# A change to a kernel

A Trainium2 kernel in raw Bass. Each change is traced through the code before it is run; then its result is given, and at the end why.

## The inputs

From the reference program:

~~~python
D_MODEL = 1024
BATCH = 1
SEQ = 1024
DEPTH = 1
CHUNK = 64
Q_BLOCK = 128
PLE_DIM = 256
D_FF = 4 * D_MODEL
EPS = 1e-6
GLA_HEADS = 4
GLA_DK = D_MODEL // 16
GLA_DV = D_MODEL // 8
GLA_GATE_RANK = 16
GLA_TAU = 16.0
GLA_WIDTH = GLA_HEADS * GLA_DV
MLA_HEADS = 8
MLA_NOPE = 64
MLA_ROPE = 32
MLA_V = 64
MLA_QK = MLA_NOPE + MLA_ROPE
MLA_Q_RANK = 256
MLA_KV_RANK = 128
MLA_WIDTH = MLA_HEADS * MLA_V
ROPE_THETA = 10000.0
D_MIX = GLA_WIDTH + MLA_WIDTH
IN_SPLITS = (GLA_HEADS * GLA_DK, GLA_HEADS * GLA_DK, GLA_WIDTH, GLA_GATE_RANK,
             GLA_WIDTH, MLA_Q_RANK, MLA_KV_RANK, MLA_ROPE)
D_IN = (GLA_HEADS * GLA_DK * 2 + GLA_WIDTH * 2 + GLA_GATE_RANK
        + MLA_Q_RANK + MLA_KV_RANK + MLA_ROPE)
CTX_LEN = 256
GRID_W = 64
N_MIXERS = 3
N_ATTN = (DEPTH + 2) // N_MIXERS
N_FNET = (DEPTH + 1) // N_MIXERS
N_RWKV = DEPTH // N_MIXERS
NORM_EPS = 1e-6
DA_HEADS = 8
DA_HEAD_DIM = D_MODEL // DA_HEADS // 2
ROPE_BASE = 10000.0
SUBLN_EPS = 1e-5
FN_GROUPS = 8
def setup_inputs(seed=0):
    out = dict(first_inputs(seed))
    for name, value in second_inputs(seed + 1).items():
        if name != "x":
            out[name + "_2"] = value
    return out
def setup_inputs(seed=0):
    import zlib
    import numpy as np
    out = dict(_drawn_inputs(seed))
    spreads = {}
    factors = {'gla_gate_b': 3.049,
     'mla_q_norm': 7.237,
     'mla_kv_norm': 3.843,
     'qk_norm_q': 6.832,
     'qk_norm_k': 6.745,
     'ple_norm': 4.795,
     'b_ple_gate': 4.874,
     'ctx_2': 8.0,
     'c_ctx_2': 7.507,
     'norm_gain_2': 8.0,
     'ada_b_2': 8.0,
     'final_gain_2': 7.722,
     'da_lam_q_2': 8.0,
     'da_lam_k_2': 8.0,
     'da_subln_gain_2': 22.15}
    for name, (base, spread) in spreads.items():
        noise = np.random.default_rng([zlib.crc32(name.encode()), seed]).standard_normal(out[name].shape)
        drawn = base * np.exp(spread * noise) if base else spread * noise
        out[name] = jnp.asarray(drawn.astype(out[name].dtype))
    for name, factor in factors.items():
        out[name] = (out[name] * factor).astype(out[name].dtype)
    return out
~~~

## The kernel

This version passes the check below. Parts that the changes do not touch are left out, as marked.

~~~python
from contextlib import ExitStack
import concourse.bass as bass
from concourse import mybir
F32 = mybir.dt.float32
F32R = mybir.dt.float32r
I32 = mybir.dt.int32
ALU = mybir.AluOpType
ACT = mybir.ActivationFunctionType
AX = mybir.AxisListType
P = 128
S = 1024
D = 1024
TT = S // P
KT = D // P
NCOL = 512
HALVES = S // NCOL
CTX = 256
CT = CTX // P
EPS = 1e-6
GH, GDK, GDV, GR = 4, 64, 128, 16
MH, MNOPE, MROPE, MV, MQK = 8, 64, 32, 64, 96
MQR, MKVR = 256, 128
DH, DD = 8, 64
D_FF = 4096
LAMBDA_INIT = 0.2
SLOTS = 4
RING = 4
class Tiles:
    def __init__(self):
        self.halves = [None, None]
    def __getitem__(self, at):
        rows, k, cols = at
        half, i = divmod(k, KT // 2)
        return self.halves[half][rows, i, cols]
class Chip:
# ... lines 36 to 40 left out
    def sb(self, name, shape, dt=F32, ctx=None, side=None):
        return (ctx or self.ctx).enter_context(self.nc.sbuf_tensor(name, shape, dt, side=side))
    def hold_x(self, name, ctx, halves=(0, 1)):
        for i in halves:
            self.Xhi.halves[i] = self.sb(f"{name}_hi{i}", [P, KT // 2, S], F32R, ctx)
            self.Xlo.halves[i] = self.sb(f"{name}_lo{i}", [P, KT // 2, S], F32R, ctx)
    def hold_latent(self, ctx):
        self.q_hi, self.q_lo, self.k_hi, self.k_lo = (
            self.sb(f"ma_{x}", [rows, 2, S], F32R, ctx) for x, rows in (("q_hi", MQK), ("q_lo", MQK + 1),
                                                                      ("k_hi", MQK + 1), ("k_lo", MQK)))
        self.qk_loaded = [self.sem(f"ma_qk_loaded{i}", ctx) for i in range(2)]
    def load_latent(self, sp, d, h):
        for place, src in ((self.q_hi[:, h % 2], d["mqk_hi"][0, h]), (self.k_hi[0:MQK, h % 2], d["mqk_hi"][1, h]),
                           (self.k_lo[:, h % 2], d["mqk_lo"][1, h]), (self.q_lo[0:MQK, h % 2], d["mqk_lo"][0, h])):
            sp.dma_start(place.bitcast(F32), src).then_inc(self.qk_loaded[h % 2], 16)
    def place_differential(self):
        keys = S + CTX
        with ExitStack() as ctx:
            sb = lambda name, shape, dt=F32: self.sb("da_" + name, shape, dt, ctx)
            sb("sums_place", [P, DH * TT, 2])
            prob, aT_lo = sb("prob", [P, 4, 2, keys]), sb("aT_lo", [P, 2, keys // P, 2 * P], F32R)
            low_score, inv, ratio = sb("low_score", [P, DH * TT, 2]), sb("inv", [P, DH * TT]), sb("ratio", [P, DH * TT])
            lam_in, lam_prod = sb("lam_in", [P, 2, 2, DD]), sb("lam_prod", [P, 2, DD])
# ... lines 64 to 88 stand in the diff
            sp.dma_start(place[:].bitcast(F32), src).then_inc(signal, 16)
    def banks(self, name, ctx, n=8):
        return [ctx.enter_context(self.nc.psum_tensor(f"{name}{i}", [P, NCOL], F32)) for i in range(n)]
    def sem(self, name, ctx):
        s = self.nc.alloc_semaphore(name)
        self.used.append(s)
        return s
    def renew_semaphores(self):
# ... lines 97 to 112 left out
    c.sums = c.sb("sums", [P, TT])
# ... lines 114 to 128 left out
class Weights:
    def __init__(self, chip, name, ctx, groups, done=None):
# ... lines 131 to 133 left out
        self.hi = c.sb(f"{name}_w_hi", [P, 2, KT, NCOL], F32R, ctx=ctx)
        self.lo = c.sb(f"{name}_w_lo", [P, 2, KT, NCOL], F32R, ctx=ctx)
# ... lines 136 to 140 left out
        self.chunks = [(g, k, ap) for g, aps in enumerate(groups) for k, ap in enumerate(aps)]
# ... lines 142 to 149 left out
        at = 0
# ... lines 151 to 154 left out
    def _loads(self, n):
        return sum(len(ap) if isinstance(ap, list) else 1 for m, (_, _, ap) in enumerate(self.chunks[:n + 1])
# ... lines 157 to 160 left out
    def split_hi(self, act, n):
# ... lines 162 to 166 left out
        self.nc.scalar.activation(self.hi[:, g % 2, k, 0:w], self.stage[:, n % SLOTS, 0:w], ACT.Copy)\
# ... lines 168 to 171 left out
    def split_lo_chunk(self, pool, n):
# ... lines 173 to 175 left out
        self.nc.gpsimd.tensor_tensor(self.lo[:, g % 2, k, 0:w], self.stage[:, n % SLOTS, 0:w],
                                     self.hi[:, g % 2, k, 0:w].bitcast(F32), ALU.subtract)\
# ... lines 178 to 181 left out
def product(nc, out, terms, cols, last_inc=None, ready=None):
    n = 0
    total = 3 * len(terms)
    for t, ((ah, al), (bh, bl)) in enumerate(terms):
# ... lines 186 to 193 left out
class GlaFirst:
# ... lines 195 to 198 left out
    def __init__(self, chip, ctx):
        c = chip
        self.c, self.nc = c, c.nc
        sb = lambda n, s, dt=F32: c.sb("gf_" + n, s, dt, ctx=ctx, side="right")
# ... lines 203 to 206 left out
        self.glowT = sb("glowT", [GR, S])
# ... lines 208 to 220 left out
        (self.loaded, self.qk_loaded, self.reset_ready, self.gl_turned, self.gl_ready, self.pre_ready, self.mag_ready,
         self.low_ready, self.ln_ready, self.b_ready, self.diff_ready, self.exp_ready, self.q_used, self.k_used,
         self.act_done, self.dve_done, self.cond_loaded, self.cond_zero, self.cond_ready) = (
            sem(x) for x in ("loaded", "qk_loaded", "reset_ready", "gl_turned", "gl_ready", "pre_ready", "mag_ready",
                             "low_ready", "ln_ready", "b_ready", "diff_ready", "exp_ready", "q_used", "k_used",
                             "act_done", "dve_done", "cond_loaded", "cond_zero", "cond_ready"))
    def difference(self, slot, block_len, ref, sign=1):
# ... lines 228 to 230 left out
        return self.nc.vector.tensor_tensor(o, bb, rr, ALU.subtract) if sign > 0 else \
            self.nc.vector.tensor_tensor(o, rr, bb, ALU.subtract)
# ... lines 233 to 247 left out
    def logarithm(self, act, bank):
# ... lines 249 to 251 left out
        self.nc.scalar.activation(self.mag[:], self.mag[:], ACT.Exp, scale=-1.0).then_inc(self.act_done, 1)
        act.wait_ge(self.act_done, 1)
        self.nc.scalar.activation(self.mag[:], self.mag[:], ACT.Ln, bias=1.0).then_inc(self.ln_ready, 1)
    def level(self, act, i):
# ... lines 256 to 261 left out
        self.nc.scalar.activation(self.expo[:, i % 2], self.diff[:, i % 2], ACT.Exp, scale=-1.0 / self.TAU)\
            .then_inc(self.exp_ready, 1)
    def both_signs(self, act):
# ... lines 265 to 269 left out
        self.nc.scalar.activation(self.expn[:], self.diff[:, 1], ACT.Exp, scale=-1.0 / self.TAU).then_inc(self.exp_ready, 1)
    def across(self, act):
        act.wait_ge(self.q_used, 3)
        act.wait_ge(self.k_used, 3)
        self.nc.scalar.activation(self.expo[:, 0], self.b[:], ACT.Exp, scale=1.0 / self.TAU).then_inc(self.exp_ready, 1)
# ... lines 275 to 278 left out
    def decayed_query(self, dve, i, need, src):
        dve.wait_ge(self.exp_ready, need)
        self.nc.vector.tensor_tensor(self.qs[:, i], self.q[:, 0], src, ALU.mult).then_inc(self.q_used, 1)
    def decayed_key(self, pool, i, need, src):
        pool.wait_ge(self.exp_ready, need)
        self.nc.gpsimd.tensor_tensor(self.ks[:, i], self.k[:, 0], src, ALU.mult).then_inc(self.k_used, 1)
    def running_sum(self, dve, bank):
# ... lines 286 to 291 left out
        nc.vector.tensor_tensor(self.low[:], self.low[:], self.mag[:], ALU.subtract).then_inc(self.dve_done, 1)
# ... lines 293 to 315 left out
def project_and_prepare(nc, chip, a, d, first):
# ... lines 317 to 345 left out
    with ExitStack() as ctx:
        sb = lambda n, s, dt=F32: c.sb("pp_" + n, s, dt, ctx=ctx)
# ... lines 348 to 350 left out
        at = TT * ZW
# ... lines 352 to 355 left out
        with ExitStack() as early:
            rows = c.sb("pp_rows", [P, 4, D], ctx=early)
# ... lines 358 to 377 left out
        v_lo = sb("v_lo", [P, MH, MV], F32R)
# ... lines 379 to 381 left out
        v_hi = sb("v_hi", [P, MH, MV], F32R)
# ... lines 383 to 392 left out
        z_loaded = [sem(f"z_loaded{i}") for i in range(SLOTS)]
# ... lines 394 to 444 left out
        def _(sp):
            def load_z(k):
# ... lines 447 to 449 left out
                sp.dma_start(stage[:, k % SLOTS, 0:GR], w_in[r, g_low:g_r]).then_inc(z_loaded[k % SLOTS], 16)
                sp.dma_start(stage[:, k % SLOTS, GR:ZW], w_in[r, c_q:c_q + ZW - GR]).then_inc(z_loaded[k % SLOTS], 16)
# ... lines 452 to 455 left out
            def load_x(t):
                if t >= 4:
                    sp.wait_ge(x_scaled, t - 3)
                sp.dma_start(rows[:, t % 4], a["x"][0, t * P:(t + 1) * P, :]).then_inc(x_loaded[t], 16)
# ... lines 460 to 474 left out
            for n, place in enumerate(u_rows):
                load_x(4 + n)
                sp.dma_start(w_f[:, n, 0:place.shape[1]], place).then_inc(u_loaded[n], 16)
# ... lines 478 to 486 left out
            def store_values(t):
                sp.wait_ge(v_lo_ready, t + 1)
                sp.dma_start(d["mv_hi"][:, t].rearrange("h p v -> p h v"), v_hi[:].bitcast(F32)).then_inc(v_out, 16)
                sp.dma_start(d["mv_lo"][:, t].rearrange("h p v -> p h v"), v_lo[:].bitcast(F32)).then_inc(v_out, 16)
# ... lines 491 to 497 left out
            for s in range(STEPS + 1):
# ... lines 499 to 513 left out
                if s == LOAD_FIRST:
# ... lines 515 to 518 left out
                    for place, at in ((first.q, 0), (first.k, 2)):
                        sp.dma_start(place, d["gqk"][at:at + 2, :, 0:NCOL].rearrange("k p s -> p k s"))\
                            .then_inc(first.qk_loaded, 16)
            sp.wait_ge(norm_gains_loaded, 64)
            sp.wait_ge(first.qk_loaded, 32)
            first.latent_stored = (q_out, 64 * TT), (v_out, 32 * TT)
        @block.gpsimd
        def _(pool):
# ... lines 527 to 586 left out
            pool.wait_ge(first.qk_loaded, 32)
# ... lines 588 to 594 left out
        def _(act):
            def split_hi(g, k):
                raw, arrived, count = staged(g, k)
                act.wait_ge(arrived, count)
# ... lines 599 to 604 left out
            def store(n):
                _, held, place = result(n)
                act.wait_ge(copied, n + 1)
                act.dma_start(place, held).then_inc(stored[n % RING], 16)
# ... lines 609 to 738 left out
        def _(dve):
# ... lines 740 to 752 left out
            def latents_low(t):
                dve.wait_ge(c_hi, 3 * t + 3)
                for j in range(3):
                    nc.vector.scalar_tensor_tensor(
                        out=cT_lo[:, t % 2, j, :], in0=c_bank[:, j * P:(j + 1) * P], scalar=gc[:, j:j + 1],
                        in1=cT_hi[:, t % 2, j, :].bitcast(F32), op0=ALU.mult, op1=ALU.subtract).then_inc(c_lo, 1)
# ... lines 759 to 780 left out
            def sums_of(t):
                b = t % 2
                dve.wait_ge(squares, 4 * t + 2)
                nc.vector.tensor_reduce(out=ssh[:, b, 0], in_=junk[:, 0:768].rearrange("p (h n) -> p h n", h=MH),
                                        op=ALU.add, axis=AX.X).then_inc(dve_step, 1)
# ... lines 786 to 814 left out
            def rope(t, q):
# ... lines 816 to 827 left out
                nc.vector.tensor_tensor(x1, rop[:, b, 0], rop[:, b, 1], ALU.subtract).then_inc(roped, 1)
                nc.vector.tensor_tensor(x2, rop[:, b, 2], rop[:, b, 3], ALU.add).then_inc(roped, 1)
            def low(t, m):
                q, g = divmod(m, 2)
                dve.wait_ge(hi_ready, 4 * t + m + 1)
                nc.vector.tensor_tensor(qk_lo[:, q, 4 * g:4 * g + 4, :],
                                        head_bank(t, m)[0:MQK].rearrange("p (h n) -> p h n", h=4),
                                        qk_hi[:, q, 4 * g:4 * g + 4, :].bitcast(F32), ALU.subtract).then_inc(lo_ready, 1)
# ... lines 836 to 839 left out
            def x_low(t, b):
                dve.wait_ge(x_hi_ready, 2 * t + b + 1)
                nc.vector.tensor_tensor(c.Xlo.halves[b][:, :, tok_of(t)],
                                        x_bank(t, b)[:].rearrange("p (j n) -> p j n", j=4),
                                        c.Xhi.halves[b][:, :, tok_of(t)].bitcast(F32), ALU.subtract).then_inc(x_lo_ready, 1)
# ... lines 845 to 865 left out
            for t in range(TT + 1):
# ... lines 867 to 883 left out
                if t == TT - 1:
                    dve.wait_ge(first.qk_loaded, 32)
# ... lines 886 to 1004 left out
def gated_linear_attention(nc, chip, a, d, first):
# ... lines 1006 to 1014 left out
    with ExitStack() as ctx:
        sb = lambda n, s, dt=F32: c.sb("gla_" + n, s, dt, ctx=ctx)
# ... lines 1017 to 1035 left out
        on = sb("on", [P, 2, CH, 2 * GDV])
# ... lines 1037 to 1047 left out
        qk_loaded = [first.qk_loaded, sem("qk_loaded1")]
# ... lines 1049 to 1053 left out
        scored, st_ready, st_used = sem("scored"), sem("st_ready"), sem("st_used")
# ... lines 1055 to 1073 left out
        def _(sp):
            def load_tokens(place, name, part, signal):
                t = parts[part]
                sp.dma_start(place[:, t], d[name][t].rearrange("t p n -> p t n")).then_inc(signal[part], 16)
# ... lines 1078 to 1084 left out
            for stored, count in first.latent_stored:
                sp.wait_ge(stored, count)
            def load_second():
                sp.dma_start(q[1][:], d["gqk"][0:2, :, second].rearrange("k p s -> p k s")).then_inc(qk_loaded[1], 16)
                sp.dma_start(k[1][:], d["gqk"][2:4, :, second].rearrange("k p s -> p k s")).then_inc(qk_loaded[1], 16)
# ... lines 1090 to 1115 left out
        def _(pool):
# ... lines 1117 to 1122 left out
            def prep(u, part):
                h, p = UNITS[u]
                kk = k[h][:, p]
                pool.wait_ge(qk_loaded[h], 32)
                if u >= 2 and part == 1:
                    pool.wait_ge(st_used, 2 * CH * (u - 1))
                for need, src, dst in ((), ((1, expo[:, 0], 0), (2, expo[:, 1], 1)), ((3, expo[:, 0], 2), (5, expn[:], 3)),
                                       ((7, expo[:, 1], 4),))[part]:
                    pool.wait_ge(exp_ready, 7 * u + need)
                    nc.gpsimd.tensor_tensor(ks[u % 2][:, dst], kk, src, ALU.mult).then_inc(k_used, 1)
# ... lines 1133 to 1143 left out
        def _(act):
# ... lines 1145 to 1187 left out
            def keys(n):
# ... lines 1189 to 1225 left out
        def _(dve):
# ... lines 1227 to 1280 left out
            def advance(n):
# ... lines 1282 to 1285 left out
                for hd in range(2):
                    rows, cols = slice(64 * hd, 64 * hd + 64), slice(GDV * hd, GDV * (hd + 1))
# ... lines 1288 to 1294 left out
                nc.vector.tensor_reduce(out=o_ss[:], in_=o_sq[:].rearrange("p (h n) -> p h n", h=2), op=ALU.add,
                                        axis=AX.X).then_inc(o_summed, 1)
# ... lines 1297 to 1324 left out
            nc.vector.tensor_reduce(out=pick[:], in_=c.ident[:].rearrange("p (j c) -> p c j", c=32)[:, 0:2, :], op=ALU.add,
                                    axis=AX.X).then_inc(pick_ready, 1)
# ... lines 1327 to 1349 left out
        def _(pe):
# ... lines 1351 to 1358 left out
            def scores(n):
                u, i = divmod(n, CH)
                par = u % 2
                tok = slice(i * P, (i + 1) * P)
# ... lines 1363 to 1370 left out
                for lv, at, n_s, ahead, n_t in BLOCKS:
                    at_s, at_t = i * P + at, i * P + at + ahead
                    for hd in range(2):
                        rows = slice(64 * hd, 64 * hd + 64)
# ... lines 1375 to 1377 left out
                        if (lv, at, n_s, ahead, n_t) == BLOCKS[-1]:
                            last.then_inc(scored, 1)
            def outputs(n):
# ... lines 1381 to 1383 left out
                tok = slice(i * P, (i + 1) * P)
# ... lines 1385 to 1396 left out
                nc.tensor.matmul(ob[:, 0:2 * GDV], qs[par][:, NQ, tok], state[:, p], start=True, stop=True,
                                 skip_group_check=True)
                for hd in range(2):
                    m = 2 * n + hd
                    pe.wait_ge(st_ready, m + 1)
                    last = nc.tensor.matmul(ob[:, GDV * hd:GDV * (hd + 1)], st[:, m % 4],
                                            vv[:, GDV * hd:GDV * (hd + 1)], start=False, stop=True,
                                            skip_group_check=True)
# ... lines 1405 to 1418 left out
            def modulate(g):
# ... lines 1420 to 1422 left out
                for half in range(2):
                    m = 2 * g + half
                    pe.wait_ge(ada_w_loaded[m % 4], 16 * (m // 4 + 1))
                    for j in range(KT // 2):
                        last = nc.tensor.matmul(banks[7][32 * j:32 * j + 32, :], cond[:, half * (KT // 2) + j, :],
                                                ada_w[:, m % 4, j], start=(half == 0), stop=(half == 1),
                                                skip_group_check=True)
# ... lines 1430 to 1451 left out
def latent_attention(nc, chip, a, d):
    c = chip
    HEADS_OUT = GH * GDV // P
    QT = S // P
# ... lines 1456 to 1475 left out
        for base, place, keys in ((W, 0, QT - r), (0, QT - r, r + 2)):
# ... lines 1477 to 1481 left out
    with ExitStack() as ctx:
        sb = lambda n, s, dt=F32: c.sb("ma_" + n, s, dt, ctx=ctx)
        sem = lambda n: c.sem("ma_" + n, ctx)
        sb("qk_place", [P, 4, 2, S])
        q_hi, q_lo, k_hi, k_lo, qk_loaded = c.q_hi, c.q_lo, c.k_hi, c.k_lo, c.qk_loaded
# ... lines 1487 to 1490 left out
        low_score, sums, inv = (sb(x, [P, U, 2]) for x in ("low_score", "sums", "inv"))
# ... lines 1492 to 1497 left out
        mask_ready, mask_copied, scored, low_score_ready, exp_ready = (
            sem(x) for x in ("mask_ready", "mask_copied", "scored", "low_score_ready", "exp_ready"))
# ... lines 1500 to 1515 left out
        def _(sp):
            for h in range(MH):
                if h >= 2:
                    sp.wait_ge(scored, 2 * PER * (h - 1))
# ... lines 1520 to 1523 left out
                for place, src in ((v[:, h % 2, :, 0], d["mv_hi"][h].rearrange("t p v -> p t v")),
                                   (v[:, h % 2, :, 1], d["mv_lo"][h].rearrange("t p v -> p t v"))):
                    sp.dma_start(place.bitcast(F32), src).then_inc(v_loaded[h % 2], 16)
                if h == 1:
                    sp.dma_start(c.H[:], a["x"][0].rearrange("(t p) n -> p t n", p=P)).then_inc(x_loaded, 16)
            for i in range(2):
                for place, at in ((c.mod_bias[:, i], 0), (mod_scale[:, i], D)):
                    sp.dma_start(place, d["mod_row"][i, at:at + D].rearrange("(k p) -> p k", p=P)).then_inc(mod_loaded, 16)
            sp.wait_ge(x_loaded, 16)
        @block.gpsimd
        def _(pool):
# ... lines 1535 to 1547 left out
            def low_out(g):
# ... lines 1549 to 1551 left out
                nc.gpsimd.tensor_tensor(place_of(c.Xlo, g), o_sum[x].rearrange("p (a n) -> p a n", n=W),
                                        place_of(c.Xhi, g).bitcast(F32), ALU.subtract).then_inc(o_lo, 1)
# ... lines 1554 to 1559 left out
        def _(pe):
            pe.wait_ge(mask_copied, 2)
            def score(u, z):
                h = u // PER
                s = h % 2
                qt, blocks, _ = parts(u)[z]
                if u == PER and z == 0:
                    pe.wait_ge(mask_copied, 4)
                if u % PER == 0 and z == 0:
                    pe.wait_ge(qk_loaded[s], 64 * (h // 2 + 1))
# ... lines 1570 to 1574 left out
                keys = blocks * P
                tile = score_tile(u, z)
                for at in range(0, keys, NCOL):
                    end = min(at + NCOL, keys)
# ... lines 1579 to 1586 left out
                last.then_inc(scored, 1)
# ... lines 1588 to 1598 left out
            def values(n):
# ... lines 1600 to 1610 left out
                for cols, j, place, skip, low, first in (todo[cut:] if half else todo[:cut]):
# ... lines 1612 to 1614 left out
                    else:
                        last = nc.tensor.matmul(o_bank[:, cols], v[:, s, j].rearrange("p a v -> p (a v)"),
                                                pT_hi[:, g % 2, place, skip:W], start=first, stop=True,
                                                skip_group_check=True)
# ... lines 1619 to 1634 left out
        def _(act):
# ... lines 1636 to 1649 left out
            def high(u, i):
                m = CHUNKS * u + i
                _, blocks, place, b = chunk(u, i)
# ... lines 1653 to 1682 left out
        def _(dve):
            def row_min(u, z):
                blocks = parts(u)[z][1]
                dve.wait_ge(scored, 2 * u + z + 1)
                nc.vector.tensor_reduce(out=low_score[:, u, z:z + 1], in_=score_tile(u, z)[:, 0:blocks * P], op=ALU.min,
                                        axis=AX.X).then_inc(low_score_ready, 1)
# ... lines 1689 to 1691 left out
            def low(u, i):
                m = CHUNKS * u + i
                _, blocks, place, b = chunk(u, i)
                where = (slice(None), u // 2 % 2, slice(place, place + blocks), slice(b * P, (b + 1) * P))
                dve.wait_ge(hi_ready, m + 1)
                nc.vector.tensor_tensor(pT_lo[where],
                                        turn_bank[m % 2][:, 0:blocks * P].rearrange("p (j q) -> p j q", q=P),
                                        pT_hi[where].bitcast(F32), ALU.subtract).then_inc(lo_ready, 1)
# ... lines 1700 to 1722 left out
def residual_to_differential(nc, chip, a, d):
# ... lines 1724 to 1767 left out
    with ExitStack() as ctx:
        sb = lambda n, s, dt=F32: c.sb("rm_" + n, s, dt, ctx=ctx)
        sem = lambda n: c.sem("rm_" + n, ctx)
        with ExitStack() as early:
            h_hi, h_lo = (c.sb(f"rm_h_{x}", [P, FT, S], F32R, ctx=early) for x in ("hi", "lo"))
# ... lines 1773 to 1777 left out
        ctx_hi, ctx_lo = (c.sb(f"ctx_{x}", [P, KT, CTX], F32R, ctx=ctx) for x in ("hi", "lo"))
# ... lines 1779 to 1820 left out
        c.z_loaded, c.v_loaded = [[dsem(f"{x}{i}") for i in range(2)] for x in ("z_loaded", "v_loaded")]
        block = ctx.enter_context(nc.Block())
        def rows(n):
# ... lines 1824 to 1877 left out
        def _(sp):
            def load(n):
                if n >= SLOTS:
                    sp.wait_ge(w_lo_ready, n - SLOTS + 1)
                sp.dma_start(stage[:, n % SLOTS], rows(n)).then_inc(loaded[n % SLOTS], 16)
# ... lines 1883 to 1911 left out
            def store(n):
                p, kind, f, at = outs[n]
                i = n % 2
                for part, t in enumerate((out_hi, out_lo)[:1 + has_low[n]]):
# ... lines 1916 to 1918 left out
                    if kind == "v":
                        held = held.rearrange("p (h n) -> p h n", h=4)
                        place = d[("dv_hi", "dv_lo")[part]][h:h + 4, :, at, :].rearrange("h p n -> p h n")
                    elif kind == "q":
                        place = d["dq"][h, part, :, columns(n)]
                    elif kind == "z":
                        place = d["dz"][h, :, columns(n)]
                    else:
                        place = d[("dk_hi", "dk_lo")[part]][h].rearrange("z p s -> (z p) s")[:, columns(n)]
                    sp.dma_start(place, held).then_inc(stored[i], 16)
# ... lines 1929 to 1956 left out
        c.dp_stored = [(stored[i], 16 * sum(1 + has_low[m] for m in range(i, N, 2))) for i in range(2)]
        @block.gpsimd
        def _(pool):
            def split_lo(n):
                hi, lo = parts(n)
# ... lines 1962 to 1968 left out
                nc.gpsimd.tensor_tensor(lo, stage[:, n % SLOTS], hi.bitcast(F32), ALU.subtract).then_inc(w_lo_ready, 1)
# ... lines 1970 to 1987 left out
            def shifted_low(t):
                for b in range(2):
                    pool.wait_ge(full_ready, 2 * t + b + 1)
                    hi, lo = ((ctx_hi, ctx_lo) if t >= TT else (c.Xhi.halves[b], c.Xlo.halves[b]))
                    ks = slice(4 * b, 4 * b + 4) if t >= TT else slice(0, 4)
                    tok = tok_of(t - TT if t >= TT else t)
                    nc.gpsimd.tensor_tensor(lo[:, ks, tok], full[b].rearrange("p (k n) -> p k n", n=P),
                                            hi[:, ks, tok].bitcast(F32), ALU.subtract).then_inc(x_lo_ready[2], 1)
# ... lines 1996 to 2018 left out
        def _(act):
            def split(n):
                act.wait_ge(loaded[n % SLOTS], 16 * (n // SLOTS + 1))
                hi, _ = parts(n)
# ... lines 2023 to 2033 left out
                nc.scalar.activation(hi, stage[:, n % SLOTS], ACT.Copy).then_inc(w_hi_ready, 1)
# ... lines 2035 to 2162 left out
        def _(dve):
# ... lines 2164 to 2167 left out
            def x_low(i, t, b):
                dve.wait_ge(x_hi_ready[i], KT * t + 4 * (b + 1))
                for j in range(4):
                    k = 4 * b + j
                    nc.vector.scalar_tensor_tensor(out=c.Xlo[:, k, tok_of(t)], in0=turn_bank[i][b][:, tok_of(j)],
                                                   scalar=c.gains[:, 1 + i, k:k + 1],
                                                   in1=c.Xhi[:, k, tok_of(t)].bitcast(F32), op0=ALU.mult,
                                                   op1=ALU.subtract).then_inc(x_lo_ready[i], 1)
# ... lines 2176 to 2190 left out
            for g in range(G):
                for o in range(UP):
# ... lines 2193 to 2198 left out
                    nc.vector.tensor_tensor(h_lo[:, f, cols_of(h)], act_r[:, n % 2], h_hi[:, f, cols_of(h)].bitcast(F32),
                                            ALU.subtract).then_inc(h_lo_ready, 1)
# ... lines 2201 to 2213 left out
            def pt_low(h):
                dve.wait_ge(pt_hi_ready, PK * (h + 1))
                for k in range(PK):
                    nc.vector.tensor_tensor(pT_lo[:, k, cols_of(h)], pt_bank[k][:], pT_hi[:, k, cols_of(h)].bitcast(F32),
                                            ALU.subtract).then_inc(pt_lo_ready, 1)
# ... lines 2219 to 2276 left out
            def low(n):
                dve.wait_ge(hi_ready, n + 1)
                stored_before(dve, n)
                lo, hi = (t[:, n % 2, 0:width(n)] for t in (out_lo, out_hi))
                if outs[n][1] == "q":
                    nc.vector.scalar_tensor_tensor(out=lo, in0=source(n), scalar=Q_SCALE, in1=hi, op0=ALU.mult,
                                                   op1=ALU.subtract).then_inc(lo_ready, 1)
                else:
                    nc.vector.tensor_tensor(lo, source(n), hi, ALU.subtract).then_inc(lo_ready, 1)
# ... lines 2286 to 2293 left out
        def _(pe):
# ... lines 2295 to 2304 left out
            def by_tile(bank, t, slot, signal, first=None):
                product(nc, bank[:], [((c.Xhi[:, k, tok_of(t)], c.Xlo[:, k, tok_of(t)]),
                                       (w_hi[:, slot, k], w_lo[:, slot, k])) for k in range(KT)], NCOL, signal,
# ... lines 2308 to 2426 left out
                    if n == KT + 2 + 4 * j:
                        turn(2, TT + j)
def differential_attention(nc, chip, a, d):
    c = chip
    K = S + CTX
    KB = K // P
    QT = S // P
    N = DH * QT
# ... lines 2435 to 2447 stand in the diff
        lam_in, lam_prod, o_sb = (c.da[x] for x in ("lam_in", "lam_prod", "o_sb"))
        lam_sum, lam_exp, lam = sb("lam_sum", [P, 2]), sb("lam_exp", [P, 2]), sb("lam", [P, 1])
        scores = [ctx.enter_context(nc.psum_tensor(f"da_scores{i}", [P, 3 * NCOL], F32)) for i in range(2)]
        bank_a, bank_b = c.banks("da_turn", ctx, 2)
        z_loaded, v_loaded = c.z_loaded, c.v_loaded
        qk_loaded = [sem(f"qk_loaded{i}") for i in range(2)]
        lam_loaded, lam_step, lam_summed, lam_exped = (
            sem("lam_loaded"), sem("lam_step"), sem("lam_summed"), sem("lam_exped"))
        scored, low_score_ready, exp_ready = sem("scored"), sem("low_score_ready"), sem("exp_ready")
# ... lines 2457 to 2467 left out
        def _(sp):
            sp.dma_start(lam_in[:, 0], a["da_lam_q_2"].to_broadcast([P, 2, DD])).then_inc(lam_loaded, 16)
            sp.dma_start(lam_in[:, 1], a["da_lam_k_2"].to_broadcast([P, 2, DD])).then_inc(lam_loaded, 16)
            for signal, count in c.dp_stored:
                sp.wait_ge(signal, count)
            c.load_head(sp, d, 1, 0, qk_loaded[1])
            c.load_head(sp, d, 1, 1, qk_loaded[1])
# ... lines 2475 to 2486 stand in the diff
        @block.tensor
        def _(pe):
            def score(n, z):
                h, qt = divmod(n, QT)
# ... lines 2491 to 2505 stand in the diff
                    pe.wait_ge(prob_ready, n + 1)
                    if n >= 3:
                        bank_a_read(pe, n)
                elif i == 2:
                    pe.wait_ge(lo_ready, CHUNKS * n + 2)
                elif n:
                    pe.wait_ge(lo_ready, CHUNKS * n)
# ... lines 2513 to 2516 left out
            def values(n):
                p, half = divmod(n - 2, 2)
                h, pair = divmod(p, QT // 2)
# ... lines 2520 to 2528 left out
                for j in HALF[half]:
                    for x, y in ((v_hi, aT_hi), (v_hi, aT_lo), (v_lo, aT_hi)):
                        last = nc.tensor.matmul(bank_a[:, 0:2 * P], x[s][:, j], y[:, p % 2, j],
                                                start=(j == HALF[half][0] and x is v_hi and y is aT_hi),
                                                stop=(j == HALF[half][-1] and x is v_lo))
                last.then_inc(o_ready, 1)
            for n in STEPS:
# ... lines 2536 to 2538 left out
                if n + 3 < N:
                    score(n + 3, 0)
                if n >= 2:
                    values(n)
                if 0 <= n < N:
                    turn(n, 2)
                if n + 3 < N:
# ... lines 2546 to 2555 stand in the diff
                    act.wait_ge(turned, CHUNKS * (n - BUF + 1))
                nc.scalar.activation(prob[:, n % BUF, z], scores[z][:, 0:K], ACT.Exp, scale=-1.0,
                                     bias=low_score[:, n, z:z + 1], accum_out=sums[:, n, z:z + 1])\
                    .then_inc(exp_ready, 1)
            def high(n, i):
                j, e = 4 * i, min(4 * i + 4, KB)
                act.wait_ge(turned, CHUNKS * n + i + 1)
# ... lines 2563 to 2565 left out
                                     turn_bank(i)[:, 0:(e - j) * P].rearrange("p (j q) -> p j q", q=P),
                                     ACT.Copy).then_inc(hi_ready, 1)
            def out(n):
                p = (n - 2) // 2
                m, i = divmod(p, 2)
                act.wait_ge(o_ready, n - 1)
                if m >= 2 and i == 0:
                    act.wait_ge(o_stored[m % 2], 16 * (m // 2))
# ... lines 2574 to 2584 stand in the diff
                    high(n, 2)
                if n + 3 < N:
                    exp(n + 3, 0)
        @block.gpsimd
        def _(pool):
            for n in range(N):
                pool.wait_ge(ratio_ready, n + 1)
                p0, p1 = prob[:, n % BUF, 0], prob[:, n % BUF, 1]
                nc.gpsimd.tensor_scalar(p1, p1, ratio[:, n:n + 1], 1.0, ALU.mult, ALU.mult).then_inc(rest_scaled, 1)
                pool.wait_ge(rest_scaled, n + 1)
# ... lines 2595 to 2609 stand in the diff
                                        axis=AX.X).then_inc(low_score_ready, 1)
            def weigh(n):
                dve.wait_ge(exp_ready, 2 * n + 2)
                nc.vector.reciprocal(inv[:, n:n + 1], sums[:, n, 1:2]).then_inc(inv_ready, 1)
                dve.wait_ge(inv_ready, n + 1)
                nc.vector.tensor_scalar(ratio[:, n:n + 1], inv[:, n:n + 1], sums[:, n, 0:1], lam[:], ALU.mult, ALU.mult)\
                    .then_inc(ratio_ready, 1)
            def low(n, i):
                j, e = 4 * i, min(4 * i + 4, KB)
                dve.wait_ge(hi_ready, CHUNKS * n + i + 1)
                q = slice((n % 2) * P, (n % 2 + 1) * P)
                nc.vector.tensor_tensor(aT_lo[:, n // 2 % 2, j:e, q],
                                        turn_bank(i)[:, 0:(e - j) * P].rearrange("p (j q) -> p j q", q=P),
                                        aT_hi[:, n // 2 % 2, j:e, q].bitcast(F32), ALU.subtract).then_inc(lo_ready, 1)
            def add(n):
                p = (n - 2) // 2
                m, i = divmod(p, 2)
                o = o_sb[:, m % 2, 2 * i * P:2 * (i + 1) * P]
                dve.wait_ge(o_ready, n - 1)
                dve.wait_ge(o_copied, p + 1)
                nc.vector.tensor_tensor(o, bank_a[:, 0:2 * P], o, ALU.add).then_inc(o_added, 1)
# ... lines 2631 to 2641 stand in the diff
                    add(n)
                if 0 <= n < N:
                    low(n, 2)
def head_norm_project(nc, chip, a, d, out):
    c = chip
    SUB_EPS = 1e-5
    QT2 = TT // HALVES
    weights = a["da_w_out_2"][0]
# ... lines 2650 to 2652 left out
    PACK = 4
    ZS = 4
    with ExitStack() as ctx:
        sb = lambda n, s, dt=F32: c.sb("hp_" + n, s, dt, ctx=ctx)
# ... lines 2657 to 2662 left out
        rows = sb("rows", [PACK, PACK, P])
# ... lines 2664 to 2676 left out
        z_loaded = [sem(f"z_loaded{i}") for i in range(ZS)]
# ... lines 2678 to 2687 left out
        def _(sp):
# ... lines 2689 to 2692 left out
            def load_z(n):
# ... lines 2694 to 2696 left out
                sp.dma_start(z[:, n % ZS], d["dz"][h, :, half * NCOL:(half + 1) * NCOL]).then_inc(z_loaded[n % ZS], 16)
# ... lines 2698 to 2736 left out
        def _(act):
# ... lines 2738 to 2748 left out
            def inverse_root(p):
# ... lines 2750 to 2754 left out
                nc.scalar.activation(rs[:, p % 2], rs[:, p % 2], ACT.Exp, scale=-0.5).then_inc(head_rstd, 1)
            act.preload_act_table_set("natural_log_exp_and_others")
# ... lines 2757 to 2780 left out
        def _(pe):
            def sums(p):
# ... lines 2783 to 2785 left out
                for i in range(PACK):
                    n = PACK * p + i
                    pe.wait_ge(squared, n + 1)
                    nc.tensor.matmul(sum_bank[p % 2][0:PACK, :], band[:, PACK - i:2 * PACK - i], sq[:, n % 2],
                                     start=(i == 0), stop=False, skip_group_check=True).then_inc(summed, 1)
                if p == 0:
                    pe.wait_ge(eps_ready, 1)
                for i in range(QT2):
                    heads = slice(PACK * pack, PACK * (pack + 1))
                    last = nc.tensor.matmul(sum_bank[p % 2][0:PACK, i * P:(i + 1) * P],
                                            eps.rearrange("p (h t) -> p t h", t=TT)[:, half * QT2 + i, heads], c.ident[:],
                                            start=False, stop=True, skip_group_check=True)
                last.then_inc(eps_added, 1)
            def wide(n):
# ... lines 2800 to 2804 left out
                nc.tensor.matmul(wide_bank[n % 2][:], rows[:, n % PACK, :], rs[:, n // PACK % 2], start=True, stop=True)\
                    .then_inc(wide_ready, 1)
            def by_head(half, h):
# ... lines 2808 to 2810 left out
                for i in range(QT2):
                    if half and h == 0:
                        pe.wait_ge(added, QT2 + i + 1)
                    tok = slice((half * QT2 + i) * P, (half * QT2 + i + 1) * P)
                    for m, (x, y) in enumerate(((c.Xhi, w.hi), (c.Xhi, w.lo), (c.Xlo, w.hi))):
                        last = nc.tensor.matmul(banks[i][:], x[:, h, tok], y[:, 0, h], start=(h == 0 and m == 0),
                                                stop=(h == DH - 1 and m == 2), skip_group_check=True)
                    if h == DH - 1:
                        last.then_inc(result_ready, 1)
            def result(half, i):
                n = half * 2 * QT2 + QT2 + i
                pe.wait_ge(added, n - QT2 + 1)
                tok = slice((half * QT2 + i) * P, (half * QT2 + i + 1) * P)
# ... lines 2824 to 2851 left out
        def _(dve):
# ... lines 2853 to 2858 left out
            nc.vector.tensor_scalar(gain[:], gain[:], 1.0 - LAMBDA_INIT, None, ALU.mult).then_inc(gain_ready, 1)
            dve.wait_ge(gain_ready, 1)
            def mix(n):
                dve.wait_ge(squared, n + 1)
                dve.wait_ge(z_loaded[n % ZS], 16 * (n // ZS + 1))
# ... lines 2864 to 2970 left out
def shape_constants():
# ... lines 2972 to 2975 left out
    axis = (f(10000.0) ** (-np.arange(0, 32, 2, dtype=f) / f(32))).astype(f)
# ... lines 2977 to 2988 left out
    for name, array in [(n, inputs[n]) for n in _INS] + list(shape_constants().items()):
        array = np.ascontiguousarray(array)
# ... lines 2991 to 2997 left out
~~~

## The check

Each version is built for the chip and then run in the instruction-level simulator with its race detector on. The run must end, and the outputs must be finite and agree with the reference within bounds. A version can fail by a data race, a semaphore race, a deadlock, NaN or inf, wrong values, a read of memory that it has not written, or a refusal by the build. The simulator fills memory that was never written with NaN and refuses most reads of bytes that still belong to an earlier tile.

## Change 1, to the kernel above

~~~diff
--- before.py
+++ after.py
@@ -64,25 +64,29 @@
             sb("space_a", [P, 256])
             aT_hi = sb("aT_hi", [P, 2, keys // P, 2 * P], F32R)
             o_sb = sb("o_sb", [P, 2, NCOL])
-            sb("space_d", [P, 3584])
+            sb("space_d", [P, 2048])
+            v_lo0 = sb("v_lo0", [P, keys // P, P], F32R)
+            sb("space_f", [P, 256])
             q0 = sb("q0", [P, 2, S], F32R)
             k_hi0, v_hi0 = sb("k_hi0", [P, 2, keys], F32R), sb("v_hi0", [P, keys // P, P], F32R)
             sb("space_b", [P, 256])
             q1, v_hi1 = sb("q1", [P, 2, S], F32R), sb("v_hi1", [P, keys // P, P], F32R)
             sb("space_c", [P, 768])
-            k_lo0, v_lo0 = sb("k_lo0", [P, 2, keys], F32R), sb("v_lo0", [P, keys // P, P], F32R)
-            sb("space_e", [P, 256])
-            k_hi1, k_lo1 = sb("k_hi1", [P, 2, keys], F32R), sb("k_lo1", [P, 2, keys], F32R)
-            v_lo1 = sb("v_lo1", [P, keys // P, P], F32R)
+            k_lo0, twin0 = sb("k_lo0", [P, 2, 3 * CTX], F32R), sb("twin0", [P, 2, S], F32R)
+            sb("space_e", [P, 512])
+            k_hi1, k_lo1 = sb("k_hi1", [P, 2, keys], F32R), sb("k_lo1", [P, 2, 3 * CTX], F32R)
+            twin1, v_lo1 = sb("twin1", [P, 2, S], F32R), sb("v_lo1", [P, keys // P, P], F32R)
         self.da = dict(prob=prob, aT_lo=aT_lo, aT_hi=aT_hi, low_score=low_score, inv=inv, ratio=ratio, lam_in=lam_in,
-                       lam_prod=lam_prod, o_sb=o_sb, q=(q0, q1), k_hi=(k_hi0, k_hi1), k_lo=(k_lo0, k_lo1),
+                       lam_prod=lam_prod, o_sb=o_sb, q=(q0, q1), twin=(twin0, twin1), k_hi=(k_hi0, k_hi1), k_lo=(k_lo0, k_lo1),
                        v_hi=(v_hi0, v_hi1), v_lo=(v_lo0, v_lo1))
     def load_head(self, sp, d, h, z, signal):
-        q, k_hi, k_lo = (self.da[x][h % 2] for x in ("q", "k_hi", "k_lo"))
+        q, twin, k_hi, k_lo = (self.da[x][h % 2] for x in ("q", "twin", "k_hi", "k_lo"))
         hi, lo = d["dk_hi"][h, z], d["dk_lo"][h, z]
         rows = slice(z * DD, (z + 1) * DD)
         for place, src in ((q[0:DD, z], d["dq"][h, 0, rows]), (q[DD:P, z], d["dq"][h, 1, rows]),
-                           (k_hi[0:DD, z], hi), (k_hi[DD:P, z], hi), (k_lo[0:DD, z], lo), (k_lo[DD:P, z], lo)):
+                           (k_hi[0:DD, z], hi), (k_hi[DD:P, z], hi), (twin[DD:P, z], d["dq"][h, 0, rows]),
+                           (k_lo[0:DD, z, 0:NCOL], lo[:, 0:NCOL]), (k_lo[DD:P, z, 0:NCOL], lo[:, NCOL:2 * NCOL]),
+                           (k_lo[0:DD, z, NCOL:], lo[:, 2 * NCOL:])):
             sp.dma_start(place.bitcast(F32), src).then_inc(signal, 16)
     def load_values(self, sp, d, h, signal):
         for place, src in ((self.da["v_hi"][h % 2], d["dv_hi"][h]), (self.da["v_lo"][h % 2], d["dv_lo"][h])):
@@ -2435,13 +2439,15 @@
     CHUNKS = -(-KB // 4)
     BUF = 4
     PIECES = [(at, min(at + NCOL, K)) for at in range(0, K, NCOL)]
+    LOW_PIECES = [(0, 0, 0, NCOL), (1, 0, NCOL, 2 * NCOL), (0, NCOL, 2 * NCOL, K)]
+    LOADS = 8
     STEPS = range(-3, N + 2)
     HALF = (range(0, KB // 2), range(KB // 2, KB))
     with ExitStack() as ctx:
         sb = lambda n, s, dt=F32: c.sb("da_" + n, s, dt, ctx=ctx)
         sem = lambda n: c.sem("da_" + n, ctx)
-        sb("place", [P, 46720])
-        q, k_hi, k_lo, v_hi, v_lo = (c.da[x] for x in ("q", "k_hi", "k_lo", "v_hi", "v_lo"))
+        sb("place", [P, 47744])
+        q, twin, k_hi, k_lo, v_hi, v_lo = (c.da[x] for x in ("q", "twin", "k_hi", "k_lo", "v_hi", "v_lo"))
         prob, aT_hi, aT_lo = (c.da[x] for x in ("prob", "aT_hi", "aT_lo"))
         low_score, inv, ratio = (c.da[x] for x in ("low_score", "inv", "ratio"))
         sums = c.da_sums
@@ -2475,12 +2481,13 @@
             c.load_values(sp, d, 1, v_loaded[1])
             for m in range(N // 4):
                 h, half = divmod(m, 2)
+                if not half and h + 2 < DH:
+                    sp.wait_ge(scored, 2 * QT * (h + 1))
+                    c.load_head(sp, d, h + 2, 0, qk_loaded[h % 2])
+                    c.load_head(sp, d, h + 2, 1, qk_loaded[h % 2])
                 sp.wait_ge(o_added, 2 * (m + 1))
                 sp.dma_start(d["do"][h, :, half * NCOL:(half + 1) * NCOL], o_sb[:, m % 2]).then_inc(o_stored[m % 2], 16)
                 if half and h + 2 < DH:
-                    sp.wait_ge(scored, 2 * QT * (h + 1))
-                    c.load_head(sp, d, h + 2, 0, qk_loaded[h % 2])
-                    c.load_head(sp, d, h + 2, 1, qk_loaded[h % 2])
                     c.load_values(sp, d, h + 2, v_loaded[h % 2])
             for i in range(2):
                 sp.wait_ge(o_stored[i], 16 * (N // 8))
@@ -2491,15 +2498,20 @@
                 s = h % 2
                 if qt == 0:
                     if h == 0:
-                        pe.wait_ge(z_loaded[z], 16 * 6)
+                        pe.wait_ge(z_loaded[z], 16 * LOADS)
                     elif z == 0:
-                        pe.wait_ge(qk_loaded[s], 16 * 12 * ((h + 1) // 2 if s else h // 2))
+                        pe.wait_ge(qk_loaded[s], 32 * LOADS * ((h + 1) // 2 if s else h // 2))
                 if n:
                     pe.wait_ge(exp_ready, 2 * n + z - 1)
+                tok = slice(qt * P, (qt + 1) * P)
                 for at, end in PIECES:
-                    for i, k in enumerate((k_hi, k_lo)):
-                        last = nc.tensor.matmul(scores[z][:, at:end], q[s][:, z, qt * P:(qt + 1) * P],
-                                                k[s][:, z, at:end], start=(i == 0), stop=(i == 1))
+                    nc.tensor.matmul(scores[z][:, at:end], q[s][:, z, tok], k_hi[s][:, z, at:end],
+                                     start=True, stop=False, skip_group_check=True)
+                for half, src, at, end in LOW_PIECES:
+                    rows = slice(half * DD, (half + 1) * DD)
+                    last = nc.tensor.matmul(scores[z][:, at:end], (twin if half else q)[s][rows, z, tok],
+                                            k_lo[s][rows, z, src:src + end - at],
+                                            start=False, stop=True, skip_group_check=True)
                 last.then_inc(scored, 1)
             def turn(n, i):
                 if i == 0:
@@ -2546,10 +2558,10 @@
                     score(n + 3, 1)
         @block.scalar
         def _(act):
-            for signal, count in c.dp_stored:
-                act.wait_ge(signal, count)
-            act.wait_ge(lam_summed, 1)
-            nc.scalar.activation(lam_exp[:], lam_sum[:], ACT.Exp).then_inc(lam_exped, 1)
+            act.preload_act_table_set("natural_log_exp_and_others")
+            def lam_exps():
+                act.wait_ge(lam_summed, 1)
+                nc.scalar.activation(lam_exp[:], lam_sum[:], ACT.Exp).then_inc(lam_exped, 1)
             def exp(n, z):
                 act.wait_ge(low_score_ready, 2 * n + z + 1)
                 if n >= BUF:
@@ -2574,11 +2586,16 @@
                 nc.scalar.activation(o_sb[:, m % 2, 2 * i * P:2 * (i + 1) * P], bank_a[:, 0:2 * P], ACT.Copy)\
                     .then_inc(o_copied, 1)
             for n in STEPS:
+                if n == 0:
+                    for signal, count in c.dp_stored:
+                        act.wait_ge(signal, count)
                 if 0 <= n < N:
                     high(n, 0)
                     high(n, 1)
                 if 0 <= n + 2 < N:
                     exp(n + 2, 1)
+                if n == -2:
+                    lam_exps()
                 if n >= 2 and n % 2 == 0:
                     out(n)
                 if 0 <= n < N:
@@ -2595,15 +2612,17 @@
                 nc.gpsimd.tensor_tensor(p0, p0, p1, ALU.add).then_inc(prob_ready, 1)
         @block.vector
         def _(dve):
-            dve.wait_ge(lam_loaded, 32)
-            nc.vector.tensor_tensor(lam_prod[:], lam_in[:, 0], lam_in[:, 1], ALU.mult).then_inc(lam_step, 1)
-            dve.wait_ge(lam_step, 1)
-            nc.vector.tensor_reduce(out=lam_sum[:], in_=lam_prod[:], op=ALU.add, axis=AX.X).then_inc(lam_summed, 1)
-            dve.wait_ge(lam_exped, 1)
-            nc.vector.tensor_tensor(lam[:], lam_exp[:, 1:2], lam_exp[:, 0:1], ALU.subtract).then_inc(lam_step, 1)
-            dve.wait_ge(lam_step, 2)
-            nc.vector.tensor_scalar(lam[:], lam[:], -LAMBDA_INIT, None, ALU.add).then_inc(lam_step, 1)
-            dve.wait_ge(lam_step, 3)
+            def lam_sums():
+                dve.wait_ge(lam_loaded, 32)
+                nc.vector.tensor_tensor(lam_prod[:], lam_in[:, 0], lam_in[:, 1], ALU.mult).then_inc(lam_step, 1)
+                dve.wait_ge(lam_step, 1)
+                nc.vector.tensor_reduce(out=lam_sum[:], in_=lam_prod[:], op=ALU.add, axis=AX.X).then_inc(lam_summed, 1)
+            def lam_minus():
+                dve.wait_ge(lam_exped, 1)
+                nc.vector.tensor_tensor(lam[:], lam_exp[:, 1:2], lam_exp[:, 0:1], ALU.subtract).then_inc(lam_step, 1)
+                dve.wait_ge(lam_step, 2)
+                nc.vector.tensor_scalar(lam[:], lam[:], -LAMBDA_INIT, None, ALU.add).then_inc(lam_step, 1)
+                dve.wait_ge(lam_step, 3)
             def row_min(n, z):
                 dve.wait_ge(scored, 2 * n + z + 1)
                 nc.vector.tensor_reduce(out=low_score[:, n, z:z + 1], in_=scores[z][:, 0:K], op=ALU.min,
@@ -2631,11 +2650,15 @@
             for n in STEPS:
                 if 0 <= n + 2 < N:
                     row_min(n + 2, 1)
+                if n == -2:
+                    lam_sums()
                 if 0 <= n < N:
                     low(n, 0)
                     low(n, 1)
                 if n + 3 < N:
                     row_min(n + 3, 0)
+                if n == -2:
+                    lam_minus()
                 if 0 <= n + 2 < N:
                     weigh(n + 2)
                 if n >= 2 and n % 2:
~~~

### Trace

1. The hunks in order.
- `place_differential`: `space_d` 3584 → 2048; `v_lo0` moves before `q0` with new `space_f`; `k_lo0`, `k_lo1` shrink to `[P, 2, 768]`; new `twin0`, `twin1` `[P, 2, S]`; `space_e` 256 → 512.
- `load_head`: 8 DMAs instead of 6; `twin[DD:P]` gets `dq[h, 0]`; `k_lo` is packed in three pieces.
- Constants: `LOW_PIECES`, `LOADS = 8`, `place` 46720 → 47744.
- SP: `load_head(h + 2)` moves ahead of the `o_added` wait, to even `m`.
- PE `score`: new wait counts; three full-height matmuls, then three 64-row matmuls into `scores[z]`.
- ACT: table preload; `lam_exps` at n = -2; the `dp_stored` waits move to n = 0.
- DVE: `lam_sums`, `lam_minus` at n = -2.

2. Layout in fp32 words per partition, keys = 1280. Before `space_d`: sums_place 128, prob 10240, aT_lo 5120, low_score 128, inv 64, ratio 64, lam_in 256, lam_prod 128, space_a 256, aT_hi 5120, o_sb 1024 = 22528. Old remainder: 3584 + 2048 + 2560 + 1280 + 256 + 2048 + 1280 + 768 + 2560 + 1280 + 256 + 2560 + 2560 + 1280 = 24320; total 46848. That differs from `place` 46720 by 128, the size of `sums_place`; `sums` is held separately as `c.da_sums`, so `place` covers the rest. New: space_d 22528–24576, v_lo0 24576–25856, space_f to 26112, q0 from 26112 (as before), k_lo0 36352–37888, twin0 37888–39936, space_e to 40448, k_hi1 40448–43008 (as before), k_lo1 to 44544, twin1 to 46592, v_lo1 to 47872. 47872 − 128 = 47744 matches the new `place`. The layout to 47872 is 191488 bytes, 4096 more than before. The allocations beneath it are left out, so the total against the limit cannot be formed.

3. Do the early head 0 loads land on live tensors? `z_loaded` and `v_loaded` are created in `residual_to_differential`, so head 0 is loaded in that phase. `k_lo0` and `twin0` span 36352–39936, inside the old `k_lo0` + `v_lo0` span 36352–40192. `v_lo0` now sits at 24576–25856, inside the former `space_d`, a place no differential tensor used. The `rm_` allocations and the waits before that `load_values` call are left out.

4. Load counts. Each `load_head` adds 16 × 8 = 128. Head 0 waits for `z_loaded[z]` ≥ `16 * LOADS` = 128. Other heads load both z on one semaphore, 256 per head. h = 1: s = 1, 256 × 1. h = 2: s = 0, 256 × 1. h = 3: 512. h = 6: 768 (heads 2, 4, 6). h = 7: 1024 (heads 1, 3, 5, 7). Each wait is the full count. Loads of head h + 2 need `scored` ≥ 16(h + 1), reached after PE has passed head h's wait, so no later DMA can fill an earlier count.

5. Written before read. `LOW_PIECES` (0, 0, 0, 512) reads `k_lo[0:64, z, 0:512]`, loaded from `lo[:, 0:512]`. (1, 0, 512, 1024) reads `k_lo[64:128, z, 0:512]` from `lo[:, 512:1024]`, with `twin[64:128]`. (0, 512, 1024, 1280) reads `k_lo[0:64, z, 512:768]` from `lo[:, 1024:1280]`, 256 wide on both sides. The unwritten `twin[0:64]` and `k_lo[64:128, z, 512:768]` are never read. Both operands of each matmul start at the same partition, 0 or 64.

6. Values. Before: (q_hi + q_lo)·(k_hi + k_lo). Now the full-height matmul gives (q_hi + q_lo)·k_hi and the 64-row one q_hi·k_lo, since `twin` holds `dq[h, 0]`. Only q_lo·k_lo is dropped; the three-term loops in `values` and `by_head` drop the same order of term, a product of two rounding residues.

7. Accumulation bits. `scores[z]` is three banks; pieces 0:512, 512:1024, 1024:1280 fall in banks 0, 1, 2. Each `start=True` matmul clears its own bank only, by the Trainium skill, "PSUM — Partial Sum Buffer", and sets bits on its columns. The `start=False` matmul onto the same columns therefore adds.

8. Row tiles in one bank? The same page warns that writes from different row tiles of one tiling mode into one bank collide. The 64-row matmuls run rows 0:64 → bank 0, rows 64:128 → bank 1, rows 0:64 → bank 2: differing row tiles meet differing banks. The neighbour before is the full-height write to bank 2, followed by rows 0:64 into bank 0. The full-height and 64-row writes to one bank are in different tiling modes. After `score` come `values` (`bank_a`), `turn` (the turn banks) or the other `scores` tensor. The Trainium skill, "TensorE: Matmul & The Clock Gate", states that matmuls start and end in program order, so `last.then_inc(scored, 1)` covers all six.

9. SP reorder, deadlock? m = 0, h = 0: waits `scored` ≥ 16, reached by `score(7, 1)` at step n = 5, before the first `do` store. ACT's `out(n)` first waits on `o_stored` at p = 4, n = 10, so PE reaches step 5 without SP. m = 2, h = 1: `scored` ≥ 32 at step 13; `out(10)` needs store m = 0, already issued; `out(14)` needs store m = 1, issued before this wait. m = 10, h = 5: `scored` ≥ 96 at step 45, store m = 10 is needed at `out(50)`. No cycle. The overwrite of `q`, `twin`, `k_hi`, `k_lo` of slot h % 2 stays behind `sp.wait_ge(scored, 2 * QT * (h + 1))`. `load_values` still follows `o_added` ≥ 2(m + 1) at odd m.

10. The lam chain at n = -2. DVE: `row_min(0, 1)`, `lam_sums`, `row_min(1, 0)`, `lam_minus`, `weigh(0)`. ACT: `exp(0, 0)` at n = -3, `exp(0, 1)`, `lam_exps`, `exp(1, 0)`. `score(1, 0)` needs `exp_ready` ≥ 1, given by `exp(0, 0)`. `lam_exps` needs `lam_summed`, which follows `row_min(0, 1)`. `lam_minus` needs `lam_exped` and ends on `lam_step` ≥ 3 before `weigh(0)` reads `lam`. The chain is acyclic and `lam_step` counts 1, 2, 3 as before.

11. The moved `dp_stored` waits. Before n = 0, ACT now runs `exp` for tiles 0, 1 and (2, 0), writing `prob` and `sums`, and `lam_exps`, without them. Could the last stores of the previous phase still read those bytes? The stores read `out_hi`, `out_lo`; `prob` spans words 128–10368. `high(0, 0)` into `aT_hi` still follows the wait, and `low` into `aT_lo` follows `hi_ready`. `lam_exp` follows `lam_loaded`, whose DMAs were issued before SP's own wait already. `prob` and `sums` lose the guard, and Pool's writes to `prob` with them. The address of `out_hi`/`out_lo` is in lines left out; the wait kept exactly ahead of the first `aT_hi` write fits an overlap there.

12. Preload. `act.preload_act_table_set("natural_log_exp_and_others")` names a set holding exp, and copy is in every set, by the Trainium skill, "ScalarE: Activation LUTs".

13. Weighing. No printed line shows a fault: counts, shapes, written regions, bank use and wait chains all close. The riskiest new access with a printed guard is the earlier overwrite of `twin`, `q` and `k_lo`, closed by `sp.wait_ge(scored, 2 * QT * (h + 1))`. Open points rest on unprinted addresses: `prob` written before `dp_stored`, the new place of `v_lo0`, and 4 KiB more SBUF. The forecast is a pass, with a data race as the likeliest alternative.

Verdict before the run: it passes the check (chance of passing: 70 in 100).

### Result

The version passed the check. It also gave the right result on a Trainium2 chip.

## Why change 1 passed

A near version failed with a data race:

~~~text
PsumBankConflict: PSUM bank conflict (core 0): PE WRITE(da_scores0) and the earlier PE WRITE(da_scores0) both use PSUM bank 1, partitions 0-31, and nothing orders them: the earlier instruction is PE instruction #8975 and engine PE is only synchronized with PE instructions through #8970. PSUM collision: two Tensor Engine matmuls from different row tiles (stationary operands at SBUF partitions 64 and 0, tiling mode 64x128) write the same PSUM bank quadrant (partitions 0-127 and 0-127) without ordering. The PE array runs different row tiles of one tiling mode concurrently; on trn2 this is NRT error 1004 (PSUM_COLLISION) at 4 or more fp32 columns per matmul and silently wrong sums at 1-2 columns [cut]
~~~

From that version to this one (the hunks that bear on the fault; one other is left out):

~~~diff
--- before.py
+++ after.py
@@ -73,7 +73,7 @@
             q1, v_hi1 = sb("q1", [P, 2, S], F32R), sb("v_hi1", [P, keys // P, P], F32R)
             sb("space_c", [P, 768])
-            k_lo0, twin0 = sb("k_lo0", [P, 2, keys // 2], F32R), sb("twin0", [P, 2, S], F32R)
-            sb("space_e", [P, 768])
-            k_hi1, k_lo1 = sb("k_hi1", [P, 2, keys], F32R), sb("k_lo1", [P, 2, keys // 2], F32R)
+            k_lo0, twin0 = sb("k_lo0", [P, 2, 3 * CTX], F32R), sb("twin0", [P, 2, S], F32R)
+            sb("space_e", [P, 512])
+            k_hi1, k_lo1 = sb("k_hi1", [P, 2, keys], F32R), sb("k_lo1", [P, 2, 3 * CTX], F32R)
             twin1, v_lo1 = sb("twin1", [P, 2, S], F32R), sb("v_lo1", [P, keys // P, P], F32R)
         self.da = dict(prob=prob, aT_lo=aT_lo, aT_hi=aT_hi, low_score=low_score, inv=inv, ratio=ratio, lam_in=lam_in,
@@ -84,8 +84,8 @@
         hi, lo = d["dk_hi"][h, z], d["dk_lo"][h, z]
         rows = slice(z * DD, (z + 1) * DD)
-        half = (S + CTX) // 2
         for place, src in ((q[0:DD, z], d["dq"][h, 0, rows]), (q[DD:P, z], d["dq"][h, 1, rows]),
-                           (k_hi[0:DD, z], hi), (k_hi[DD:P, z], hi), (k_lo[0:DD, z], lo[:, 0:half]),
-                           (k_lo[DD:P, z], lo[:, half:2 * half]), (twin[DD:P, z], d["dq"][h, 0, rows])):
+                           (k_hi[0:DD, z], hi), (k_hi[DD:P, z], hi), (twin[DD:P, z], d["dq"][h, 0, rows]),
+                           (k_lo[0:DD, z, 0:NCOL], lo[:, 0:NCOL]), (k_lo[DD:P, z, 0:NCOL], lo[:, NCOL:2 * NCOL]),
+                           (k_lo[0:DD, z, NCOL:], lo[:, 2 * NCOL:])):
             sp.dma_start(place.bitcast(F32), src).then_inc(signal, 16)
     def load_values(self, sp, d, h, signal):
@@ -2440,6 +2440,6 @@
     BUF = 4
     PIECES = [(at, min(at + NCOL, K)) for at in range(0, K, NCOL)]
-    LOW_PIECES = [(0, 0, NCOL), (1, K // 2, 2 * NCOL), (1, 2 * NCOL, K), (0, NCOL, K // 2)]
-    LOADS = 7
+    LOW_PIECES = [(0, 0, 0, NCOL), (1, 0, NCOL, 2 * NCOL), (0, NCOL, 2 * NCOL, K)]
+    LOADS = 8
     STEPS = range(-3, N + 2)
     HALF = (range(0, KB // 2), range(KB // 2, KB))
@@ -2508,8 +2508,8 @@
                     nc.tensor.matmul(scores[z][:, at:end], q[s][:, z, tok], k_hi[s][:, z, at:end],
                                      start=True, stop=False, skip_group_check=True)
-                for half, at, end in LOW_PIECES:
+                for half, src, at, end in LOW_PIECES:
                     rows = slice(half * DD, (half + 1) * DD)
                     last = nc.tensor.matmul(scores[z][:, at:end], (twin if half else q)[s][rows, z, tok],
-                                            k_lo[s][rows, z, at - half * (K // 2):end - half * (K // 2)],
+                                            k_lo[s][rows, z, src:src + end - at],
                                             start=False, stop=True, skip_group_check=True)
                 last.then_inc(scored, 1)
~~~

The easiest place to break is the set of three 64-row matmuls into `scores[z]`, which spans three banks: 0:512, 512:1024, 1024:1280. The deciding rule is in the Trainium skill, "PSUM — Partial Sum Buffer", and the message agrees with it: writes from different row tiles of one tiling mode into one bank × quadrant collide.

The near version cut `k_lo` at `K // 2` = 640, inside bank 1. Its `LOW_PIECES` held `(1, K // 2, 2 * NCOL)`, rows 64:128 into columns 640:1024, and `(0, NCOL, K // 2)`, rows 0:64 into columns 512:640. One matmul and no wait lie between them. The message names `da_scores0`, bank 1, and stationary operands at partitions 64 and 0, so these two are the pair: no other bank of that tensor gets 64-row writes from both row tiles.

The line that keeps this version right is `LOW_PIECES = [(0, 0, 0, NCOL), (1, 0, NCOL, 2 * NCOL), (0, NCOL, 2 * NCOL, K)]`. It cuts at 512 and 1024, so each bank gets one 64-row write: rows 0:64, 64:128, 0:64. `load_head` packs `k_lo` to match, 512 + 256 = `3 * CTX` wide, in three DMAs; with them a call issues 8, hence `LOADS = 8`. Full-height writes to the same banks stand in both versions; the message concerns the 64x128 mode only.

The trace in hindsight. Step 8 decided it: each 64-row matmul was mapped to its bank, and differing row tiles met differing banks. Step 9 is false in its PE step numbers: `score(n + 3, 1)` puts `score(7, 1)` at n = 4, not 5, and the counts 32 and 96 are reached at n = 12 and 44, not 13 and 45. Its conclusion stands, since the waits are met one step earlier than it says. Steps 2, 3 and 11 rested on left-out lines: the SBUF total, the new place of `v_lo0`, and the address of `out_hi`/`out_lo`. Step 11's remark that the kept wait "fits an overlap there" was a guess, as was step 2's reading of the 128-word gap. The build settles the space doubt. The simulator run reported no race for `prob` written before `dp_stored` or for `v_lo0`; the correct chip result agrees but does not prove ordering.

To carry over. When a change splits a matmul into 64-row tiles that write one PSUM tensor, map each piece's output columns to 512-column banks and check that no bank × quadrant receives writes from both row tiles without a wait for the earlier write or an explicit drain between them.
